# A change to a kernel

A Trainium2 kernel in raw Bass. Each change is traced through the code before it is run; then its result is given, and at the end why.

## The inputs

From the reference program:

~~~python
D_MODEL = 1024
BATCH = 1
SEQ = 256
DEPTH = 2
MLA_HEADS = 16
MLA_Q_RANK = 384
MLA_KV_RANK = 256
MLA_NOPE = 64
MLA_ROPE = 32
MLA_QK = MLA_NOPE + MLA_ROPE
MLA_V = 64
ROPE_THETA = 10000.0
Q_BLOCK = 128
GLA_HEADS = 4
GLA_DK = D_MODEL // 2 // GLA_HEADS
GLA_DV = D_MODEL // GLA_HEADS
GLA_GATE_RANK = 16
GLA_TAU = 16.0
GLA_CHUNK = 64
PEER_HEADS = 8
PEER_NKEYS = 128
PEER_EXPERTS = PEER_NKEYS * PEER_NKEYS
PEER_QDIM = 128
PEER_HALF = PEER_QDIM // 2
PEER_TOPK = 16
PEER_BLOCK = 128
NORM_EPS = 1e-6
N_MLA = (DEPTH + 1) // 2
N_GLA = DEPTH // 2
DEPTH_2 = 1
CHUNK = 64
D_CONV = 1024
CONV_WIDTH = 3
HEAD_DIM = 64
N_HEADS = 16
D_ATT = N_HEADS * HEAD_DIM
N_GROUPS = 4
EXPERTS_PER_GROUP = 8
N_EXPERTS = N_GROUPS * EXPERTS_PER_GROUP
TOP_K = 2
D_EXPERT = 512
MOE_BLOCK = 256
EPS = 1e-6
SPLITS = (D_CONV, D_CONV, D_CONV, D_ATT, D_ATT, D_ATT, N_HEADS, D_MODEL, D_MODEL)
D_IN_PROJ = sum(SPLITS)
_drawn_inputs = setup_inputs
def setup_inputs(seed=0):
    out = dict(first_inputs(seed))
    for name, value in second_inputs(seed + 1).items():
        if name != "x":
            out[name + "_2"] = value
    return out
def setup_inputs(seed=0):
    import zlib
    import numpy as np
    out = dict(_drawn_inputs(seed))
    spreads = {}
    factors = {'gla_b_g': 3.02, 'conv_b_2': 4.092, 'norm_final_g_2': 2.881}
    for name, (base, spread) in spreads.items():
        noise = np.random.default_rng([zlib.crc32(name.encode()), seed]).standard_normal(out[name].shape)
        drawn = base * np.exp(spread * noise) if base else spread * noise
        out[name] = __import__('jax').numpy.asarray(drawn.astype(out[name].dtype))
    for name, factor in factors.items():
        out[name] = (out[name] * factor).astype(out[name].dtype)
    return out
~~~

## The kernel

This version passes the check below. Parts that the changes do not touch are left out, as marked.

~~~python
import numpy as np
import concourse.bass as bass
from concourse import mybir
from contextlib import ExitStack
P = 128
S, D = 256, 1024
NT = S // P
KD = D // P
BANK = 512
EPS = 1e-6
NEG = -1e30
QR, KVR, ROPE, NOPE, DV = 384, 256, 32, 64, 64
H, QK = 16, NOPE + ROPE
HALF = ROPE // 2
GH, GDK, GDV, GR, CH = 4, 128, 256, 16, 64
# ... lines 16 to 20 left out
FH, FD = 16, 64
# ... lines 22 to 24 left out
GANG = P // SLOTS
QUADS = NE // GANG
PLACES = 8
NW, PIECE = 5, 2048
RU, RV = 9, 9
# ... lines 30 to 32 left out
NU = 4 * P
# ... lines 34 to 56 left out
def stage_jobs(stage, v):
# ... lines 58 to 67 left out
        return ["x0", "x1", "q0", "q1"] + [f"s{i}" for i in range(4)]
    if stage == "gla":
        return ["x0", "x1", "q", "k", "v0", "v1", "r0", "r1", "low", "gate", "kd", "at", "kv00", "kv01", "kv10",
                "kv11", "o0", "o1", "oT0", "oT1", "out0", "out1"]
    if stage == "mixa":
        return ["x00", "x01"]
# ... lines 74 to 80 stand in the diff
def attention_order(t):
    return [f"m{t}_{g}" for g in range(H // 2)]
def stage_steps(kind, stage, v):
    if kind == "dve":
        if stage == "mla":
            if v:
                return attention_order(1) + ["n1", "resid"]
            return (["xn", "cos_arg", "later_xn", "later_cos_arg", "lat", "qn", "kn", "later_lat"] + attention_order(0)
                    + ["n0", "later_qn", "resid"])
        if stage == "route":
            return (["xn", "later_kn", "shift0", "ready0"] if v == 0 else ["xn"]) + ["shift", "ready"]
        if stage == "gla":
            return ["xn", "abs", "b", "qd", "kd", "at", "state1", "on", "state2", "resid"]
# ... lines 94 to 100 stand in the diff
    if stage == "mla":
        return ([] if v else ["trig", "later_trig"]) + [f"e{v}_{g}" for g in range(H // 2)]
    if stage == "route":
        return ["exp0", "exp"] if v == 0 else ["exp"]
    if stage == "gla":
# ... lines 106 to 113 left out
    for key in STAGES:
# ... lines 115 to 122 left out
def banks():
    bank_of, before, used = {}, {}, [0] * NB
    for job, n in JOB.items():
        bank = min(range(stage_banks(*job[:2])), key=lambda b: used[b])
# ... lines 127 to 129 left out
BANK_OF, BANK_BEFORE = banks()
# ... lines 131 to 154 left out
def gather_order():
    order, n = [("u", n) for n in range(RU)] + [("v", n) for n in range(RV)], RV
    for m in range(RU, NU):
        order.append(("u", m))
        while n < NU and n + v_ahead(n) <= m:
            order.append(("v", n))
            n += 1
    return order + [("v", m) for m in range(n, NU)]
def row_targets():
    out, n = [0] * len(JOB), 0
    for g, beside in enumerate(BESIDE):
        n = g * P + LAG + 1 if g else 0
        for key in ([("route", 0)] if g == 0 else []) + beside:
            more = stage_rows(*key)
            for name in stage_jobs(*key):
                n += more.get(name, 0)
# ... lines 171 to 173 left out
SHARED = [NU - 1 - 2 * i for i in reversed(range(6))]
def summed(n):
    return n - sum(m < n for m in SHARED)
class Rows:
# ... lines 178 to 190 left out
    def close(self, g):
        self.until((g + 1) * P + LAG + (1 if g < 3 else 0))
def stage_pieces(stage, v):
# ... lines 194 to 208 left out
    if stage == "mix":
        out = []
        out += two("w_in_2", ["v01", "v11"], 5 * D)
        out.append(("w_in_2", 6 * D, FH, "f"))
        for m, c in (("cc", 1), ("cu", 2), ("cb", 0), ("q", 3), ("k", 4)):
            out += two("w_in_2", [f"{m}1", f"{m}3"], c * D)
        for m, c in (("gc", 6), ("ga", 7)):
            out += two("w_in_2", [f"{m}1", f"{m}3"], c * D + FH)
# ... lines 217 to 224 left out
PIECES = [(key, half) for key in STAGES for piece in stage_pieces(*key) for half in halves(*piece)]
def build(nc, a, out):
# ... lines 227 to 230 left out
    with ctx:
# ... lines 232 to 236 left out
        ident = sb("ident", [P, P])
        mask = sb("mask", [P, 2 * P])
        zeros, causal = mask[:, 0:P], mask[:, P:2 * P]
        ones = sb("ones", [P, P])
        before = sb("before", [P, P])
# ... lines 242 to 254 left out
        b_forget = sb("b_forget", [FH, 1])
        small = sb("small", [P, 256])
        rows = sb("rows", [P, (RU + RV) * D + NW * PIECE])
        ring = rows[:, (RU + RV) * D:].rearrange("p (s n) -> p s n", s=NW)
        u_rows = rows[:, 0:RU * D].rearrange("p (r d) -> p r d", r=RU)
        v_rows = rows[:, RU * D:(RU + RV) * D].rearrange("p (r d) -> p r d", r=RV)
        kept = sb("kept", [P, 6144])
        work = sb("work", [P, 8960])
# ... lines 263 to 270 left out
        def carve(region, at, *shape):
            n = int(np.prod(shape))
            v = region[:, at:at + n]
            if len(shape) == 2:
                v = v.rearrange("p (a b) -> p a b", a=shape[0])
            if len(shape) == 3:
                v = v.rearrange("p (a b c) -> p a b c", a=shape[0], b=shape[1])
            return v
# ... lines 279 to 291 left out
        l_xn, l_xT = carve(rows, 0, D), carve(rows, D, KD, P)
        l_q, l_lat, l_k = carve(rows, 0, H, QK), carve(rows, 2048, QR + KVR + ROPE), carve(rows, 2720, H, QK)
        l_cT = carve(rows, 4256, 5, P)
        p_down, p_out = carve(rows, 4256, KD, QR + KVR + ROPE), carve(rows, 9632, KD, D)
# ... lines 296 to 325 left out
        x_q, x_k = carve(work, 4112, KD, S), carve(work, 6160, KD, S)
        x_v = carve(rows, 8192, NT, D)
        x_oT = carve(rows, 10240, KD, S)
        x_cum, x_f = diag[:, 2:4, :].rearrange("p a b -> p (a b)"), carve(kept, 3072, S)
        x_cc, x_cb = carve(rows, 0, KD, S), carve(rows, 2048, KD, S)
# ... lines 331 to 337 stand in the diff
        x_out = [carve(work, 6144, D), carve(work, 4096, D)]
        hn = carve(work, 0, NT, D)
        e_xT = carve(work, 2048, KD, P)
        e_X = carve(work, 3072, 2, D)
        e_P = carve(work, 5120, NT, P)
# ... lines 343 to 377 left out
        filled = sem("filled")
        emptied = sem("emptied")
# ... lines 380 to 386 left out
        v_used = sem("v_used")
# ... lines 388 to 413 left out
        def heads_of(g):
            return [4 * (g // 2) + g % 2, 4 * (g // 2) + g % 2 + 2]
# ... lines 416 to 418 left out
        def piece_source(what, c0, n, k0, kn):
            if what[:-1].endswith("_gain"):
                return a[what.split("_")[0] + "_norm_g"][int(what[-1]):int(what[-1]) + 1, :].to_broadcast([P, D])
            if what == "mix_gain":
                return a["norm_mix_g_2"].to_broadcast([P, D])
# ... lines 424 to 426 left out
            if w is None:
# ... lines 428 to 436 left out
        def e_place(at):
            return (rows[:, 12288:16384], rows[:, 16384:20480], rows[:, 4096:8192], kept[:, 0:4096],
                    rows[:, 20480:24576], rows[:, 24576:28672], rows[:, 0:4096], rows[:, 8192:12288])[at % PLACES]
# ... lines 440 to 442 left out
        def e_here(eng, r, i, odd, m):
            for e in range(GANG):
                at = 3 * GANG * odd + GANG * m + e
                half = r * QUADS // 2 + i
                eng.wait_ge(e_w[at % PLACES], 16 * (3 * half + at // PLACES + 1))
        def load_matrix(eng, i, odd, m, e, cs=slice(0, None), here=None):
            w = (a["w_e_gate_2"], a["w_e_up_2"], a["w_e_down_2"])[m]
            src = w[bass.ds(GANG * (2 * i + odd) + e, 1), :, :].rearrange("e (p k) n -> p (e k) n", p=P)
            at = 3 * GANG * odd + GANG * m + e
            eng.dma_start(e_matrix(odd, m, e)[:, :, cs], src[:, :, cs]).then_inc(here or e_w[at % PLACES], 16)
        @block.sync
        def _(sp):
# ... lines 455 to 457 left out
            sp.dma_start(px[:, 1, :], a["attn_norm_g"][0:1, :].to_broadcast([P, D])).then_inc(first_gain_here, 16)
# ... lines 459 to 462 left out
            for n, (key, (what, c0, cols, last, k0, kn)) in enumerate(PIECES):
                if key == ("mix", 0) and PIECES[n - 1][0] != key:
                    sp.wait_ge(u_used, NU)
# ... lines 466 to 469 left out
                if n == NW - 1:
                    for i in range(2):
                        first_weight(p_out, a["mla_w_o"], i * KD // 2, (i + 1) * KD // 2).then_inc(out_here[i], 16)
                    sp.dma_start(e_rgain.unsqueeze(2), a["norm_ffn_g_2"].rearrange("o (k p) -> p k o", p=P), allow_slow_non_contiguous=True).then_inc(e_given, 16)
# ... lines 474 to 482 left out
            def load_four(r, i, odd):
                n = r * QUADS + 2 * i + odd
                last_four = isinstance(n, int) and n == QUADS - 1
                if isinstance(n, int) and n == 0:
                    for e in (3, 0, 1, 2):
                        first_free(GANG + e)
                        load_matrix(sp, i, odd, 1, e)
                    sp.dma_start(fin_gain, a["norm_final_g_2"].to_broadcast([P, D])).then_inc(fin_ready, 16)
                else:
                    sp.wait_ge(e_gu_filled, 2 * n)
                    for e in range(GANG):
                        load_matrix(sp, i, odd, 0, e)
                    sp.wait_ge(e_y_filled, 2 * n)
                    for e in range(GANG):
                        load_matrix(sp, i, odd, 1, e)
                sp.wait_ge(e_gu_filled, 2 * n + 1)
                if last_four:
                    for e in range(GANG):
                        load_matrix(sp, i, odd, 2, e, slice(0, BANK), e_half)
                for e in range(GANG):
                    load_matrix(sp, i, odd, 2, e, slice(BANK if last_four else 0, None))
# ... lines 504 to 521 left out
        def _(pool):
            pool.memset(ident[:], 0.0)
            pool.memset(causal, 0.0)
            pool.memset(ones[:], 1.0)
# ... lines 526 to 532 left out
            pool.affine_select(out=ident[:], in_=ident[:], compare_op=ALU.not_equal, fill=1.0, base=0,
                               pattern=[[-1, P]], channel_multiplier=1)
            pool.affine_select(out=causal, in_=causal, compare_op=ALU.is_ge, fill=-NEG, base=0,
# ... lines 536 to 538 left out
            second = rows[:, 0:CH]
            pool.affine_select(out=chunk_causal[:], in_=chunk_causal[:], compare_op=ALU.is_ge, fill=0.0, base=0,
                               pattern=[[1, CH]], channel_multiplier=-1)
            pool.affine_select(out=second, in_=ones[:, 0:CH], compare_op=ALU.is_ge, fill=0.0, base=CH,
# ... lines 543 to 560 left out
            def fetch_v(n):
# ... lines 562 to 564 left out
                elif n >= RV:
                    pool.wait_ge(v_used, summed(n - RV + 1))
# ... lines 567 to 577 left out
        def _(dve):
            links = [0]
            def link(ins):
                links[0] += 1
                ins.then_inc(dve_link, 1)
                dve.wait_ge(dve_link, links[0])
            def V(name, key):
                dve.sem_inc(dve_step, 1)
                done_names.append(key + (name,))
# ... lines 587 to 589 left out
            def got(key, name):
                last_got[0] = JOB[key + (name,)]
                rows_done.upto(last_got[0] - 1)
                dve.wait_ge(emptied, last_got[0])
# ... lines 594 to 602 left out
            def inverse_root(s, n):
                y, half = small[:, 80:80 + n], small[:, 100:100 + n]
                link(V_.tensor_scalar(half.bitcast(i32), s.bitcast(i32), 1, None, ALU.logical_shift_right))
                link(V_.tensor_scalar(y.bitcast(i32), half.bitcast(i32), -1.0, float(0x5f3759df), ALU.mult, ALU.add))
                for i in range(3):
                    link(V_.scalar_tensor_tensor(half, y, -0.5, y, ALU.mult, ALU.mult))
                    link(V_.tensor_tensor(half, half, s, ALU.mult))
                    link(V_.scalar_tensor_tensor(s if i == 2 else y, half, 1.5, y, ALU.add, ALU.mult))
            def norm(src, dst, gain):
                link(V_.tensor_tensor_reduce(out=dst, in0=src, in1=src, scale=1.0, scalar=0.0, op0=ALU.mult,
                                             op1=ALU.add, accum_out=small[:, 0:1]))
                rstd(0, 1, D)
                link(V_.scalar_tensor_tensor(dst, src, small[:, 0:1], gain, ALU.mult, ALU.mult))
            piece = [0]
            def gain_piece():
                n = next(i for i in range(piece[0], len(PIECES)) if "gain" in PIECES[i][1][0])
# ... lines 619 to 625 stand in the diff
                    low = small[:, 8 + 2 * (g % 2):10 + 2 * (g % 2)]
                    rows_done.upto(JOB[key + (f"S{t}_{g}",)] - 1)
                    if g >= 2:
# ... lines 629 to 636 stand in the diff
                    if g == divide_0_behind:
                        divide(key, 0, x_o[0])
            def divide(key, t, o):
                got(key, f"O{t}_7")
                den = small[:, 128 + H * t:128 + H * (t + 1)]
                o3 = o.rearrange("p (h d) -> p h d", h=H)
                link(V_.reciprocal(den, den))
                link(V_.tensor_tensor(o3, o3, den.unsqueeze(2).to_broadcast([P, H, DV]), ALU.mult))
# ... lines 645 to 664 left out
            def latents(lat, unread):
                for c, (o, n) in enumerate(((0, QR), (QR, KVR))):
                    last = V_.tensor_tensor_reduce(out=unread[:, o:o + n], in0=lat[:, o:o + n], in1=lat[:, o:o + n],
                                                   scale=1.0 / n, scalar=0.0, op0=ALU.mult, op1=ALU.add,
# ... lines 669 to 675 left out
            def key_rope(t, lat):
                rope, kr, kr_sum = lat[:, QR + KVR:], m_kr, small[:, 44:45]
                link(V_.tensor_tensor_reduce(out=kr, in0=rope, in1=rope, scale=1.0, scalar=0.0, op0=ALU.mult,
# ... lines 679 to 686 left out
                V_.tensor_tensor(kr[:, 0:HALF], m_krt[:, 0, :], m_krt[:, 1, :], ALU.subtract)
                link(V_.tensor_tensor(kr[:, HALF:], m_krt[:, 2, :], m_krt[:, 3, :], ALU.add))
            def query_norm(t, q):
# ... lines 690 to 693 left out
                link(V_.tensor_tensor(q, q, ss.unsqueeze(2).to_broadcast([P, H, QK]), ALU.mult))
                link(V_.tensor_tensor(q, q, qn_gain[:].unsqueeze(1).to_broadcast([P, H, QK]), ALU.mult))
                x1, x2 = q[:, :, NOPE:NOPE + HALF], q[:, :, NOPE + HALF:QK]
                sin, cos = (m_trig[t][:, j, :].unsqueeze(1).to_broadcast([P, H, HALF]) for j in (2, 3))
# ... lines 698 to 701 left out
                V_.tensor_tensor(x1, rope[:, 0], rope[:, 1], ALU.subtract)
                link(V_.tensor_tensor(x2, rope[:, 2], rope[:, 3], ALU.add))
            def key_norm(k, unread):
# ... lines 705 to 709 left out
                V_.tensor_tensor(k_nope, k_nope, ss.unsqueeze(2).to_broadcast([P, H, NOPE]), ALU.mult)
                link(V_.tensor_tensor(k[:, :, NOPE:QK], kr.unsqueeze(1).to_broadcast([P, H, ROPE]),
                                      ss.unsqueeze(2).to_broadcast([P, H, ROPE]), ALU.mult))
            def mla(t):
                key = ("mla", t)
                if t == 0:
# ... lines 716 to 743 left out
                    attend(key, 0, m_S, float(QK) ** -0.5)
# ... lines 745 to 750 left out
                else:
                    attend(key, 1, m_S, float(QK) ** -0.5)
# ... lines 753 to 775 left out
            def choose(key, first, end, ru, rp, gates, picks):
# ... lines 777 to 794 left out
                for dst, rows_of, n in ((wide, slice(0, WIDE), PK), (narrow, slice(WIDE, PK), NARROW)):
                    full = list(dst.shape)
                    last = V_.tensor_tensor(dst, val[:, :, 0, rows_of].unsqueeze(3).to_broadcast(full),
                                            val[:, :, 1, 0:n].unsqueeze(2).to_broadcast(full), ALU.add)
# ... lines 799 to 803 left out
                link(V_.tensor_tensor(gt, r_best[:, heads], r_best[:, heads, 0:1].to_broadcast([P, n_heads, PK]), ALU.subtract))
# ... lines 805 to 816 left out
                link(V_.tensor_tensor(sel[:, 1, :], digit[:, 2, :], digit[:, 3, :], ALU.subtract))
                idf = r_idf.rearrange("p (h c) k -> p h c k", c=2)[:, heads]
                ranks = ((slice(0, 8), 8), (slice(8, PK), PK))
                for c in range(2):
                    ab = sel[:, c, :].rearrange("p (h k) -> p h k", h=n_heads)
                    got_ab = ab_of[:, c, :].rearrange("p (h k) -> p h k", h=n_heads)
                    for ks, n in ranks:
                        full = [P, n_heads, 8, n]
                        last = V_.tensor_tensor(t4[:, :, ks, 0:n], ab[:, :, ks].unsqueeze(3).to_broadcast(full),
                                                iota16[:, 0:n].unsqueeze(1).unsqueeze(1).to_broadcast(full), ALU.is_equal)
                    link(last)
                    rows_after(FIRST_STEPS + 1 + 3 * c, 17 + 3 * c, 22)
                    for ks, n in ranks:
                        last = V_.tensor_tensor(t4[:, :, ks, 0:n], t4[:, :, ks, 0:n],
                                                idf[:, :, c, 0:n].unsqueeze(2).to_broadcast([P, n_heads, 8, n]), ALU.mult)
# ... lines 832 to 846 left out
                link(V_.tensor_tensor(gt, gt, den.unsqueeze(2).to_broadcast([P, n_heads, PK]), ALU.mult))
                V("ready0" if early else "ready", key)
            def row(n):
                if n >= P + LAG and (n - LAG) % P == 0:
                    add_experts((n - LAG) // P - 1)
                if n < NU:
# ... lines 853 to 861 left out
                    V_.tensor_tensor_reduce(out=u, in0=u, in1=tokens, scale=1.0, scalar=0.0, op0=ALU.mult,
                                            op1=ALU.add, accum_out=hid[:, r:r + 1]).then_inc(u_used, 1)
                n -= LAG - LEAD - BLK
                if n >= BLK and n % BLK == 0 and n <= NU:
# ... lines 866 to 869 left out
                    if n < NU:
                        return
                    dve.wait_ge(wgt_ready, NU // BLK)
# ... lines 873 to 878 left out
            def add_experts(g):
                t = g % 2
                dve.wait_ge(v_used, summed((g + 1) * P))
# ... lines 882 to 886 left out
            def gla(t):
# ... lines 888 to 894 left out
                V("abs", key)
                part(2, 8)
                dve.wait_ge(act_step, STEP["act"][key + ("ln",)])
                link(V_.scalar_tensor_tensor(g_z, g_z, 0.0, g_e, ALU.min, ALU.subtract))
                link(V_.tensor_scalar(g_z, g_z, 1.0 / TAU, None, ALU.mult))
                for hh in range(GH):
                    for c in range(2):
                        cs = slice(c * CH, (c + 1) * CH)
                        last = V_.tensor_tensor_scan(g_b[:, hh, cs], ones[:, 0:CH], g_z[:, hh, cs], 0.0, ALU.mult, ALU.add)
# ... lines 904 to 915 left out
                link(V_.scalar_tensor_tensor(g_at, g_at, 3e38, chunk_causal[:].unsqueeze(1).to_broadcast([P, GH, CH]),
# ... lines 917 to 920 left out
                for hh in range(GH):
                    last = V_.scalar_tensor_tensor(g_mid[:, hh, :], g_state[:, hh, :], g_eb[:, hh, CH - 1:CH], kv[0][:, hh, :],
# ... lines 923 to 935 left out
                link(V_.tensor_tensor(o3, o3, ss.unsqueeze(2).to_broadcast([P, GH, GDV]), ALU.mult))
                link(V_.tensor_tensor(o3, o3, on_gain[:].unsqueeze(1).to_broadcast([P, GH, GDV]), ALU.mult))
# ... lines 938 to 940 left out
                for hh in range(GH):
                    last = V_.scalar_tensor_tensor(g_state[:, hh, :], g_mid[:, hh, :], g_eb[:, hh, P - 1:P], kv[1][:, hh, :],
# ... lines 943 to 953 left out
            def mix(v):
                key = ("mix", 0)
                got(("mixa", 0), "x01")
                norm(h[:, 1, :], x_xn, mix_gain[0])
                V("xn1", key)
                got(key, "f")
                link(V_.scalar_tensor_tensor(x_nf_(), x_f[0:FH], -1.0, x_f[0:FH], ALU.mult, ALU.max))
# ... lines 961 to 969 stand in the diff
                link(V_.tensor_tensor(x_z[:, :, 2:], x_cc, x_cu, ALU.mult))
                for c in range(KD):
                    link(V_.tensor_scalar(x_cc[:, c, :], x_z[:, c, 0:S], conv_w[:, 0, c:c + 1], conv_b[:, c:c + 1], ALU.mult, ALU.add))
                    for i in (1, 2):
                        link(V_.scalar_tensor_tensor(x_cc[:, c, :], x_z[:, c, i:i + S], conv_w[:, i, c:c + 1], x_cc[:, c, :],
                                                     ALU.mult, ALU.add))
# ... lines 976 to 988 stand in the diff
                link(V_.tensor_tensor(x_yc, x_yc, x_gc, ALU.mult))
                for i in range(4):
                    got(key, f"ya{i}")
                    cs = slice(2 * i, 2 * i + 2)
                    link(V_.tensor_tensor(x_ya[:, cs, :], x_ya[:, cs, :], x_ga[:, cs, :], ALU.mult))
# ... lines 994 to 997 left out
                link(V_.tensor_tensor(e_router, e_router, e_rgain.unsqueeze(2).to_broadcast([P, KD, NG + NE]), ALU.mult))
# ... lines 999 to 1006 left out
            def inverse_rms(t):
                link(V_.tensor_tensor_reduce(out=hn[:, t, :], in0=h[:, t, :], in1=h[:, t, :], scale=1.0, scalar=0.0,
# ... lines 1009 to 1014 left out
            def x_nf_():
                return x_xn[0:FH, 0:S]
            def moe(v):
# ... lines 1018 to 1027 left out
                iota8 = iota16[:, 0:8].unsqueeze(1).to_broadcast([P, NT, 8])
                at = e_tmp[:, 0, 0:16].bitcast(u32).rearrange("p (t e) -> p t e", t=NT)
                atf = e_tmp[:, 0, 16:32].rearrange("p (t e) -> p t e", t=NT)
                def each(col):
                    return col.to_broadcast([P, NT, 8])
# ... lines 1033 to 1043 left out
                link(V_.tensor_tensor(e_le, le, oh.unsqueeze(3).to_broadcast([P, NT, NG, EPG]), ALU.mult))
# ... lines 1045 to 1050 left out
                def in_group(dst, x):
                    full = [P, NT, NG, EPG]
                    link(V_.tensor_tensor(dst.rearrange("p t (g e) -> p t g e", g=NG), x.unsqueeze(2).to_broadcast(full),
                                          oh.unsqueeze(3).to_broadcast(full), ALU.mult))
# ... lines 1055 to 1057 left out
                V_.tensor_tensor(g4, g4, e_gtop[:, :, 0:1].to_broadcast([P, NT, NG]), ALU.subtract)
                link(V_.tensor_tensor(e2[:, :, 1:2], e2[:, :, 1:2], e2[:, :, 0:1], ALU.subtract))
# ... lines 1060 to 1062 left out
                V("xn1", key)
# ... lines 1064 to 1066 left out
                def counts_and_weights():
# ... lines 1068 to 1076 left out
                    V_.tensor_tensor(a8, a8, each(sm.unsqueeze(2)), ALU.mult)
                    link(V_.tensor_tensor(den, sm, e2[:, :, 1:2].rearrange("p t o -> p (t o)"), ALU.mult))
                    link(V_.tensor_tensor(x8, x8, each(den.unsqueeze(2)), ALU.mult))
                    link(V_.tensor_tensor(w8, a8, x8, ALU.add))
                    in_group(e_W, w8)
                def four(r, i, odd):
# ... lines 1083 to 1089 left out
                    slot = e_iota[:, r * SLOTS:(r + 1) * SLOTS].unsqueeze(1).unsqueeze(1).to_broadcast(full)
                    pick = e_P.rearrange("p t (e s) -> p t e s", e=GANG)
                    made = V_.tensor_tensor(pick, slot, rk[:, :, cs].unsqueeze(3).to_broadcast(full), ALU.is_equal)
# ... lines 1093 to 1096 left out
                    V_.tensor_tensor(e_Pw.rearrange("p t (e s) -> p t e s", e=GANG), pick,
                                     e_W[:, :, cs].unsqueeze(3).to_broadcast(full), ALU.mult).then_inc(e_P_ready, 1)
# ... lines 1099 to 1121 left out
                link(V_.tensor_tensor_reduce(out=e_out[:, 1, :], in0=h[:, 1, :], in1=h[:, 1, :], scale=1.0, scalar=0.0, op0=ALU.mult,
# ... lines 1123 to 1133 left out
            for g, beside in enumerate(BESIDE):
                for stage, v in beside:
                    run[stage](v)
                rows_done.close(g)
# ... lines 1138 to 1142 left out
        def _(act):
            A_ = nc.scalar
            done_jobs, done_steps, links = [], [], [0]
            def empty(key, name, *moves):
                act.wait_ge(filled, JOB[key + (name,)])
                for dst, src, func, scale, bias in moves:
                    last = A_.activation(dst, src, func, scale=scale, bias=bias) if bias is not None else \
                        A_.activation(dst, src, func, scale=scale)
# ... lines 1151 to 1154 left out
            def table_for(func):
                A_.activation(small[:, 200:201], ones[:, 0:1], func)
            def copy(key, name, dst, cols=None, scale=1.0, func=ACT.Copy, parts=P):
                src = job_bank(key, name)
                if cols is not None:
                    src = src[:, 0:cols]
                src = src[0:parts]
                n = len(dst.shape)
                if n == 3:
                    src = src.rearrange("p (a b) -> p a b", a=dst.shape[1])
                empty(key, name, (dst, src, func, scale, None))
# ... lines 1166 to 1170 left out
            def link(ins):
                links[0] += 1
                ins.then_inc(act_link, 1)
                act.wait_ge(act_link, links[0])
            def attend(key, t, Sb, pT, o, other=lambda g: None):
                w = (t + 1) * P
                def exps(g):
                    seen(key, f"m{t}_{g}")
                    for e in range(2):
                        s = Sb[:, g % 2, e * w:(e + 1) * w]
                        den = 128 + H * t + heads_of(g)[e]
                        low = 8 + 2 * (g % 2) + e
                        last = A_.activation(s, s, ACT.Exp, scale=-1.0, bias=small[:, low:low + 1], accum_out=small[:, den:den + 1])
                        if e == 0:
                            last.then_inc(emptied, 1)
                            done_jobs.append(key + (f"S{t}_{g}",))
                    A(f"e{t}_{g}", key, last)
                    rows_done.upto(JOB[key + (f"S{t}_{g}",)])
                exps(0)
                exps(1)
                other(-1)
                for g in range(H // 2):
                    copy(key, f"T{t}_{g}", pT[:, g % 2, 0:2 * w], 2 * w)
                    if g + 2 < H // 2:
                        exps(g + 2)
                    other(g)
                    h0, h1 = heads_of(g)
                    copy(key, f"O{t}_{g}", o.rearrange("p (h d) -> p h d", h=H)[:, h0:h1 + 1:2, :], P)
# ... lines 1199 to 1201 left out
            def mla(t):
# ... lines 1203 to 1214 left out
                def later(g):
# ... lines 1216 to 1222 left out
                if t == 0:
# ... lines 1224 to 1247 left out
                    attend(key, 0, m_S, m_pT, m_o, later)
                    keys_values("later_kv", 3, l_k, 1)
                else:
                    attend(key, 1, m_S, m_pT, l_o)
# ... lines 1252 to 1292 left out
            def row(n):
                if n >= BLK and n % BLK == 0 and n <= NU:
# ... lines 1295 to 1299 left out
                if 0 <= n < NU:
# ... lines 1301 to 1304 left out
                    at = summed(n)
                    if at >= DIAGS:
                        act.wait_ge(v_used, at - DIAGS + 1)
                    A_.activation(diag[:, at % DIAGS, :], ident[:], ACT.Copy, scale=wgt[:, n % P:n % P + 1]).then_inc(diag_ready, 1)
            rows_done = Rows(row)
            def gla(t):
# ... lines 1311 to 1313 left out
                copy(key, "q", g_qT, scale=float(GDK) ** -0.5)
# ... lines 1315 to 1322 left out
                seen(key, "abs")
                last = A_.activation(g_e, g_e, ACT.Exp, scale=-1.0)
                A("exp", key, last)
                act.wait_ge(act_step, STEP["act"][key + ("exp",)])
                A("ln", key, A_.activation(g_e, g_e, ACT.Ln, bias=1.0))
# ... lines 1328 to 1330 left out
                A("eb", key, A_.activation(g_enb, g_b, ACT.Exp, scale=-1.0))
                rows_done.part(JOB[key + ("gate",)], 5, 8)
                for hh in range(GH):
                    for c in range(2):
                        cs = slice(c * CH, (c + 1) * CH)
                        last = A_.activation(g_kd[:, hh, cs], g_b[:, hh, cs], ACT.Exp, scale=-1.0,
                                             bias=g_b[:, hh, (c + 1) * CH - 1:(c + 1) * CH])
# ... lines 1338 to 1350 left out
            def mixa(v):
                for i in range(2):
                    copy(("mixa", 0), f"x0{i}", x_xT[:, 4 * i:4 * i + 4, 0:P])
            def mix(v):
                key = ("mix", 0)
# ... lines 1356 to 1361 stand in the diff
                    copy(key, f"x1{i}", x_xT[:, 4 * i:4 * i + 4, P:S])
                for i in range(2):
                    values(i, 1)
                empty(key, "f", (x_f[0:FH], job_bank(key, "f")[0:FH, 0:S], ACT.Identity, 1.0, b_forget[:, :]))
                def four(m, dst, **how):
# ... lines 1367 to 1369 left out
                seen(key, "abs")
                nf = x_xn[0:FH, 0:S]
                A("exp", key, A_.activation(nf, nf, ACT.Exp, scale=-1.0))
                act.wait_ge(act_step, STEP["act"][key + ("exp",)])
                A("ln", key, A_.activation(nf, nf, ACT.Ln, bias=1.0))
                four("cu", x_cu)
# ... lines 1376 to 1383 stand in the diff
                    copy(key, f"oT{t}_{i}", x_oT[:, 4 * i:4 * i + 4, t * P:(t + 1) * P])
                def conv_out(i):
                    seen(key, "convy")
                    quarter("yc", i, x_yc)
                def between(t, g):
# ... lines 1389 to 1391 left out
                    elif name in ("yc0", "yc1"):
                        conv_out(int(name[2]))
                    elif name:
                        quarter(name[:2], int(name[2]), x_gc if name[:2] == "gc" else x_ga)
                for t in range(NT):
# ... lines 1397 to 1403 stand in the diff
                conv_out(2)
                for i in range(2):
                    turned(1, i)
                conv_out(3)
                four("ya", x_ya)
                seen(key, "m3")
                for e in range(1, GANG):
                    load_matrix(act, 0, 0, 0, e)
# ... lines 1412 to 1467 left out
            for dst, src in ((lat_gain[:, 0:QR], a["mla_g_q_lat"].to_broadcast([P, QR])),
                             (lat_gain[:, QR:], a["mla_g_kv_lat"].to_broadcast([P, KVR])),
                             (qn_gain[:, :], a["mla_g_qn"].to_broadcast([P, QK])),
                             (kn_gain[:, :], a["mla_g_kn"].to_broadcast([P, QK])),
                             (on_gain[:, :], a["gla_g_on"].to_broadcast([P, GDV])),
# ... lines 1473 to 1484 left out
            for g, beside in enumerate(BESIDE):
                for stage, v in beside:
                    run[stage](v)
                rows_done.close(g)
# ... lines 1489 to 1493 left out
        def _(pe):
            mm, tp = nc.tensor.matmul, nc.tensor.transpose
            done_jobs, piece = [], [0]
            def idle(n):
                for _ in range(n):
                    mm(psum[:, 7, 0:2 * P], ones[:], mask[:], start=True, stop=True)
            def seen(key, name):
                pe.wait_ge(dve_step, STEP["dve"][key + (name,)])
            def got(key, name):
                pe.wait_ge(emptied, JOB[key + (name,)])
            def open_bank(key, name):
                n = JOB[key + (name,)]
                if BANK_BEFORE[n]:
                    pe.wait_ge(emptied, BANK_BEFORE[n])
                return job_bank(key, name)
            def close(key, name, last):
                last.then_inc(filled, 1)
                done_jobs.append(key + (name,))
                rows_done.upto(JOB[key + (name,)])
# ... lines 1513 to 1529 left out
            def transposes(key, name, sources):
                bank, at = open_bank(key, name), 0
                for s in sources:
                    parts, n = s.shape[1], s.shape[0]
                    last = tp(bank[0:parts, at:at + n], s, ident[0:n, 0:n])
                    at += n
                close(key, name, last)
            def chunks(x, i):
                return [x[:, c * P:(c + 1) * P] for c in range(4 * i, 4 * i + 4)]
            def project(key, name, lhs, rhs, kn, cols):
                bank = open_bank(key, name)
                for k in range(kn):
                    last = mm(bank[:, 0:cols], lhs(k), rhs(k), start=k == 0, stop=k == kn - 1)
                close(key, name, last)
            def project_T(key, name, w, cols, x, n):
                bank = open_bank(key, name)
                for i, c0 in enumerate(cols):
                    for k in range(KD):
                        last = mm(bank[:, i * n:(i + 1) * n], w.at(k)[:, c0:c0 + P], x[:, k, :], start=k == 0, stop=k == KD - 1)
                close(key, name, last)
            def attend(key, t, score, Sb, pT, vals, other=lambda g: None):
                w = (t + 1) * P
                def scores(g):
                    bank = open_bank(key, f"S{t}_{g}")
                    last = score(g, [bank[:, e * w:(e + 1) * w] for e in range(2)], w)
                    close(key, f"S{t}_{g}", last)
                scores(0)
                scores(1)
                other(-1)
                for g in range(H // 2):
                    pe.wait_ge(act_step, STEP["act"][key + (f"e{t}_{g}",)])
                    transposes(key, f"T{t}_{g}", [Sb[:, g % 2, c * P:(c + 1) * P] for c in range(2 * (t + 1))])
                    if g + 2 < H // 2:
                        scores(g + 2)
                    other(g)
                    got(key, f"T{t}_{g}")
                    bank = open_bank(key, f"O{t}_{g}")
                    for e in range(2):
                        for kt in range(t + 1):
                            c = e * (t + 1) + kt
                            last = mm(bank[:, e * DV:(e + 1) * DV], pT[:, g % 2, c * P:(c + 1) * P], vals(kt, heads_of(g)[e]),
                                      start=kt == 0, stop=kt == t)
                    close(key, f"O{t}_{g}", last)
# ... lines 1573 to 1576 left out
            def mla(t):
                key = ("mla", t)
                held = []
                def down(name, i, x):
                    c0, cols = ((0, BANK), (BANK, QR + KVR + ROPE - BANK))[i]
                    bank = open_bank(key, name)
                    for k in range(KD):
# ... lines 1584 to 1586 left out
                        last = mm(bank[:, 0:cols], x[:, k, :], p_down[:, k, c0:c0 + cols], start=k == 0, stop=k == KD - 1)
                    close(key, name, last)
# ... lines 1589 to 1597 left out
                def turned_heads(name, i, x):
                    transposes(key, f"{name}{i}", [x[:, hh, :] for hh in range(4 * i, 4 * i + 4)])
                def later(g):
# ... lines 1601 to 1611 left out
                def score(g, banks, w):
                    for e in range(2):
                        hh = heads_of(g)[e]
                        q = m_qT[0:QK, hh, :] if t == 0 else l_qT[hh // 8][0:QK, hh % 8, :]
                        last = mm(banks[e], q, k_T[0:QK, hh, 0:w], start=True, stop=True)
                    return last
                def values(kt, hh):
                    return k_V[:, kt, hh * DV:(hh + 1) * DV]
                if t == 0:
# ... lines 1621 to 1652 left out
                    attend(key, 0, score, m_S, m_pT, values, later)
                    keys_values("later_kv", 3, l_cT)
                else:
                    got(("route", 0), "later_kT3")
                    attend(key, 1, score, m_S, m_pT, values)
# ... lines 1658 to 1672 left out
            def route(v):
# ... lines 1674 to 1683 left out
                def scores(i):
                    bank = open_bank(key, f"s{i}")
                    for j in range(4):
                        hh, c = 4 * (i // 2) + j, i % 2
                        half = slice(c * 64, (c + 1) * 64)
                        last = mm(bank[:, j * P:(j + 1) * P], r_qT[half, hh, :], sub_keys[half, v // 2, :], start=True, stop=True)
                    close(key, f"s{i}", last)
                if v == 0:
# ... lines 1692 to 1697 left out
                    for i in range(4):
                        transposes(key, f"later_kT{i}", [l_k[:, hh, :] for hh in range(4 * i, 4 * i + 4)])
# ... lines 1700 to 1705 left out
            def row(n):
# ... lines 1707 to 1714 left out
                at = summed(n)
                pe.wait_ge(v_here[n % RV], 16 * (n // RV + 1))
                pe.wait_ge(diag_ready, at + 1)
                for c in range(2):
                    last = mm(psum[:, 6 + c, :], diag[:, at % DIAGS, :], v_rows[:, n % RV, c * BANK:(c + 1) * BANK],
                              start=r == 0, stop=summed(n + 1) == summed((g + 1) * P))
                last.then_inc(v_used, 1)
            rows_done = Rows(row)
            def gla(t):
# ... lines 1724 to 1733 left out
                w, bank = Weight(), open_bank(key, "low")
                for k in range(KD):
                    last = mm(bank[0:GR, 0:P], w.at(k), xT[:, k, :], start=k == 0, stop=k == KD - 1)
                close(key, "low", last)
                got(key, "low")
                bank = open_bank(key, "gate")
                for hh in range(GH):
                    last = mm(bank[:, hh * P:(hh + 1) * P], w_g2[:, hh * GDK:(hh + 1) * GDK], g_low[0:GR, :], start=True, stop=True)
                close(key, "gate", last)
                seen(key, "kd")
                transposes(key, "kd", [g_kd[:, hh, :] for hh in range(GH)])
                bank = open_bank(key, "at")
                for hh in range(GH):
                    for c in range(2):
                        cs = slice(c * CH, (c + 1) * CH)
                        last = mm(bank[cs, hh * CH:(hh + 1) * CH], g_enb[:, hh, cs], g_qT[:, hh, cs], start=True, stop=True)
                close(key, "at", last)
                got(key, "kd")
                for c in range(2):
                    cs = slice(c * CH, (c + 1) * CH)
                    for i in range(2):
                        bank = open_bank(key, f"kv{c}{i}")
                        for e in range(2):
                            hh = 2 * i + e
                            last = mm(bank[:, e * GDV:(e + 1) * GDV], g_kdn[cs, hh, :], g_v[cs, hh * GDV:(hh + 1) * GDV],
                                      start=True, stop=True)
                        close(key, f"kv{c}{i}", last)
                seen(key, "state1")
                for i in range(2):
                    bank = open_bank(key, f"o{i}")
                    for e in range(2):
                        hh = 2 * i + e
                        for c in range(2):
                            cs = slice(c * CH, (c + 1) * CH)
                            dst = bank[cs, e * GDV:(e + 1) * GDV]
                            mm(dst, g_at[cs, hh, :], g_v[cs, hh * GDV:(hh + 1) * GDV], start=True, stop=False)
                            last = mm(dst, g_qT[:, hh, cs], (g_state, g_mid)[c][:, hh, :], start=False, stop=True)
                    close(key, f"o{i}", last)
# ... lines 1772 to 1783 left out
            def mix(v):
# ... lines 1785 to 1798 left out
                def conv_out(i):
                    seen(key, "convy")
# ... lines 1801 to 1809 left out
                pe.wait_ge(u_used, NU)
                for i in range(2):
                    values(i, 0)
                seen(key, "xn1")
# ... lines 1814 to 1817 left out
                    values(i, 1)
                w, bank = Weight(), open_bank(key, "f")
                for k in range(KD):
                    last = mm(bank[0:FH, 0:S], w.at(k), x_xT[:, k, :], start=k == 0, stop=k == KD - 1)
                close(key, "f", last)
                for m in ("cc", "cu", "cb", "q", "k"):
# ... lines 1824 to 1840 stand in the diff
                conv_out(2)
                for i in range(2):
                    turned(1, i)
                conv_out(3)
                got(key, "oT1_1")
                for i in range(4):
                    quarter_T("ya", i, x_oT)
                ws = [Weight(), Weight()]
                def out(i, t):
                    bank = open_bank(key, f"o{i}{t}")
                    for k in range(KD):
                        if k % 2 == 0 and t == i == 0:
                            seen(key, f"m{k // 2}")
                        last = mm(bank, x_yc[:, k, t * P:(t + 1) * P], ws[i].at(k), start=k == 0, stop=k == KD - 1)
                    close(key, f"o{i}{t}", last)
# ... lines 1856 to 1867 left out
            def moe(v):
# ... lines 1869 to 1875 left out
                bank = open_bank(key, "rank")
                mm(bank[:, 0:NE], before[:], e_A[:, 0, :], start=True, stop=True)
                mm(bank[:, NE:2 * NE], ones[:], e_A[:, 0, :], start=True, stop=False)
                mm(bank[:, NE:2 * NE], before[:], e_A[:, 1, :], start=False, stop=True)
                mm(bank[:, 2 * NE:3 * NE], ones[:], e_A[:, 0, :], start=True, stop=False)
                close(key, "rank", mm(bank[:, 2 * NE:3 * NE], ones[:], e_A[:, 1, :], start=False, stop=True))
                got(key, "rank")
                def four(r, i, odd):
# ... lines 1884 to 1889 left out
                    for q in range(2):
                        for c in range(4):
                            for t in range(NT):
                                ch = 4 * q + c
                                last = mm(psum[:, 4 + q, c * P:(c + 1) * P], hn[:, t, ch * P:(ch + 1) * P], e_P[:, t, :],
                                          start=t == 0, stop=t == NT - 1)
                        last.then_inc(e_X_filled, 1)
                    for m in range(2):
                        e_here(pe, r, i, odd, m)
                        for k in range(KD):
                            if m == 0 and k % 4 == 0:
                                pe.wait_ge(e_X_read, 2 * n + k // 4 + 1)
                            for e in range(GANG):
                                cs = slice(e * SLOTS, (e + 1) * SLOTS)
                                last = mm(psum[cs, 6 + m, :], e_xT[:, k, cs], e_matrix(odd, m, e)[:, k, :],
# ... lines 1905 to 1907 left out
                    for t in range(NT):
                        last = tp(psum[:, 4, t * P:(t + 1) * P], e_Pw[:, t, :], ident[:])
                    last.then_inc(e_turned, 1)
                    pe.wait_ge(e_act_ready, n + 1)
                    for j in range(F // P):
                        last = tp(psum[:, 6, j * P:(j + 1) * P], e_act[:, j * P:(j + 1) * P], ident[:])
# ... lines 1914 to 1919 left out
                    for c in range(2):
                        if last_four and c == 1:
                            e_here(pe, r, i, odd, 2)
                        for j in range(F // P):
                            for e in range(GANG):
                                cs = slice(e * SLOTS, (e + 1) * SLOTS)
                                last = mm(psum[cs, 4 + c, :], e_actT[:, j, cs], e_matrix(odd, 2, e)[:, j, c * BANK:(c + 1) * BANK],
                                          start=j == 0, stop=j == F // P - 1)
                        last.then_inc(e_y_filled, 1)
                    for c in range(2):
                        pe.wait_ge(e_y_read, 2 * n + c + 1)
                        for t in range(NT):
                            last = mm(psum[:, 2 * t + c, :], e_PwT[:, t, :], e_y[:, c * BANK:(c + 1) * BANK],
# ... lines 1933 to 1950 left out
            for g, beside in enumerate(BESIDE):
                for stage, v in beside:
                    run[stage](v)
                rows_done.close(g)
# ... lines 1955 to 1994 left out
~~~

## The check

Each version is built for the chip and then run in the instruction-level simulator with its race detector on. The run must end, and the outputs must be finite and agree with the reference within bounds. A version can fail by a data race, a semaphore race, a deadlock, NaN or inf, wrong values, a read of memory that it has not written, or a refusal by the build. The simulator fills memory that was never written with NaN and refuses most reads of bytes that still belong to an earlier tile.

## Change 1, to the kernel above

~~~diff
--- before.py
+++ after.py
@@ -74,7 +74,6 @@
     if stage == "mix":
         return (["v00", "v10", "x10", "x11", "v01", "v11"]
                 + ["f"] + [f"{m}{i}" for m in ("cc", "cu", "cb", "q", "k") for i in range(4)]
-                + [f"fb{i}" for i in range(H // 2)]
                 + attention_jobs(0, BETWEEN[0]) + attention_jobs(1, BETWEEN[1])
                 + ["yc2"] + turned_jobs(1) + ["yc3"] + [f"ya{i}" for i in range(4)] + ["o00", "o10", "o01", "x00", "x01", "o11", "r0"])
     return ["x10", "x11", "r1", "rank"]
@@ -94,7 +93,7 @@
         if stage == "mixa":
             return ["xn0"]
         if stage == "mix":
-            return (["xn1", "abs", "cum", "convy", "bias"] + attention_order(0) + attention_order(1)[:4] + ["n0"]
+            return (["xn1", "abs", "cum", "convy"] + attention_order(0) + attention_order(1)[:4] + ["n0"]
                     + attention_order(1)[4:] + ["n1"] + [f"m{i}" for i in range(4)]
                     + ["router", "resid0", "rstd0", "xn0"])
         return ["resid1", "rstd1", "picked", "shift", "xn1", "keys", "sum0"]
@@ -331,7 +330,6 @@
         x_cu = carve(rows, 4096, KD, S)
         x_gc, x_ga = x_cu, carve(kept, 0, KD, S)
         x_S, x_pT = (px[:, i, :].rearrange("p (a b) -> p a b", a=2) for i in range(2))
-        x_bias = [carve(rows, 6144, H, P), carve(rows, 12288, H, S)]
         x_o = [carve(kept, 3328 + t * D, D) for t in range(NT)]
         x_xn = carve(kept, 2048, D)
         x_yc, x_ya = x_cc, x_xT
@@ -619,7 +617,7 @@
                 piece[0] = n + 1
                 dve.wait_ge(weights[n % NW], 16 * (n // NW + 1))
                 return piece_view(n)
-            def attend(key, t, Sb, scale, bias=None, divide_0_behind=None):
+            def attend(key, t, Sb, scale, divide_0_behind=None):
                 w = (t + 1) * P
                 for g in range(H // 2):
                     s = Sb[:, g % 2, 0:2 * w].rearrange("p (a w) -> p a w", a=2)
@@ -629,8 +627,7 @@
                         dve.wait_ge(filled, JOB[key + (f"T{t}_{g - 2}",)])
                     dve.wait_ge(filled, JOB[key + (f"S{t}_{g}",)])
                     bank = job_bank(key, f"S{t}_{g}")[:, 0:2 * w].rearrange("p (a w) -> p a w", a=2)
-                    h0, h1 = heads_of(g)
-                    more = mask[:, 2 * P - w:].unsqueeze(1).to_broadcast([P, 2, w]) if bias is None else bias[:, h0:h1 + 1:2, :]
+                    more = mask[:, 2 * P - w:].unsqueeze(1).to_broadcast([P, 2, w])
                     link(V_.scalar_tensor_tensor(s, bank, -scale, more, ALU.mult, ALU.add))
                     link(V_.tensor_reduce(low, s, X, ALU.min))
                     V(f"m{t}_{g}", key)
@@ -961,9 +958,9 @@
                 V("abs", key)
                 act_got(key, "ln", "f")
                 link(V_.scalar_tensor_tensor(x_f[0:FH], x_f[0:FH], 0.0, x_nf_(), ALU.min, ALU.subtract))
-                link(V_.tensor_tensor_scan(x_cum[0:FH, 0:P], ones[0:FH, :], x_f[0:FH, 0:P], 0.0, ALU.mult, ALU.add))
+                link(V_.tensor_tensor_scan(x_cum[0:FH, 0:P], ones[0:FH, :], x_f[0:FH, 0:P], 0.0, ALU.mult, ALU.subtract))
                 link(V_.tensor_tensor_scan(x_cum[0:FH, P:S], ones[0:FH, :], x_f[0:FH, P:S], x_cum[0:FH, P - 1:P],
-                                           ALU.mult, ALU.add))
+                                           ALU.mult, ALU.subtract))
                 V("cum", key)
                 V_.memset(x_z[:, :, 0:2], 0.0)
                 got(key, "cu3")
@@ -976,13 +973,8 @@
                 got(key, "cb3")
                 link(V_.tensor_tensor(x_cb, x_cb, x_cc, ALU.mult))
                 V("convy", key)
-                got(key, f"fb{H // 2 - 1}")
-                later = causal.unsqueeze(1).to_broadcast([P, H, P])
-                V_.tensor_tensor(x_bias[0], x_bias[1][:, :, 0:P], later, ALU.add)
-                link(V_.tensor_tensor(x_bias[1][:, :, P:S], x_bias[1][:, :, P:S], later, ALU.add))
-                V("bias", key)
-                attend(key, 0, x_S, 1.0, x_bias[0])
-                attend(key, 1, x_S, 1.0, x_bias[1], divide_0_behind=3)
+                attend(key, 0, x_S, 1.0)
+                attend(key, 1, x_S, 1.0, divide_0_behind=3)
                 divide(key, 1, x_o[1])
                 got(key, "yc3")
                 dve.wait_ge(act_step, STEP["act"][key + ("sig",)])
@@ -1356,6 +1348,8 @@
                 def values(i, t):
                     copy(key, f"v{i}{t}", x_v[:, t, i * BANK:(i + 1) * BANK])
                 act.wait_ge(v_taken, len(SHARED))
+                act.wait_ge(v_used, summed(NU))
+                load_matrix(act, 0, 0, 0, 0)
                 for i in range(2):
                     values(i, 0)
                 for i in range(2):
@@ -1376,8 +1370,6 @@
                 four("cb", x_cb)
                 four("q", x_q, scale=FD ** -0.5)
                 four("k", x_k)
-                for i in range(H // 2):
-                    copy(key, f"fb{i}", x_bias[1][:, 2 * i:2 * i + 2, :])
                 def quarter(m, i, dst):
                     copy(key, f"{m}{i}", dst[:, 2 * i:2 * i + 2, :])
                 def turned(t, i):
@@ -1397,7 +1389,6 @@
                     attend(key, t, x_S, x_pT, x_o[t], lambda g: between(t, g))
                 act.dma_start(e_router, a["w_router"].rearrange("(k p) n -> p k n", p=P)).then_inc(e_given, 16)
                 act.dma_start(e_gain, a["norm_ffn_g_2"].to_broadcast([P, D])).then_inc(e_given, 16)
-                load_matrix(act, 0, 0, 0, 0)
                 act.wait_ge(emptied, JOB[key + ("ga3",)])
                 A_.activation(x_gc, x_gc, ACT.Sigmoid)
                 A("sig", key, A_.activation(x_ga, x_ga, ACT.Sigmoid))
@@ -1824,17 +1815,14 @@
                     for i in range(4):
                         quarter_T(m, i, x_xT)
                 seen(key, "cum")
-                for i in range(H // 2):
-                    bank = open_bank(key, f"fb{i}")
-                    for e in range(2):
-                        pick = ident[0:FH, 2 * i + e:2 * i + e + 1].to_broadcast([FH, P])
-                        last = mm(bank[:, e * S:(e + 1) * S], pick, x_cum[0:FH, :], start=True, stop=True)
-                    close(key, f"fb{i}", last)
+                got(key, "k3")
                 for t in range(NT):
                     def score(g, banks, w):
                         for e, hh in enumerate(heads_of(g)):
                             half = slice(hh % 2 * FD, (hh % 2 + 1) * FD)
-                            last = mm(banks[e], x_q[half, hh // 2, t * P:(t + 1) * P], x_k[half, hh // 2, 0:w], start=True, stop=True)
+                            mm(banks[e], x_q[half, hh // 2, t * P:(t + 1) * P], x_k[half, hh // 2, 0:w], start=True, stop=False)
+                            pick = ident[0:FH, hh:hh + 1].to_broadcast([FH, P])
+                            last = mm(banks[e], pick, x_cum[0:FH, 0:w], start=False, stop=True)
                         return last
                     attend(key, t, score, x_S, x_pT, lambda kt, hh: x_v[:, kt, hh * FD:(hh + 1) * FD],
                            lambda g: between(t, g))
~~~

### Trace

1. Hunks in order.
- `stage_jobs`: eight `fb` jobs leave `mix`, so JOB numbers and PSUM banks shift.
- `stage_steps`: `bias` leaves the DVE list.
- Views: `x_bias` goes (rows 6144..8192 and 12288..16384).
- DVE `attend`: the `bias` argument goes, and `more` is always the mask.
- Scans: `x_cum` is built with `ALU.subtract`.
- DVE `mix`: the `fb7` wait, the two bias adds and `V("bias")` go.
- ACT `mix`: `act.wait_ge(v_used, summed(NU))` and `load_matrix(act, 0, 0, 0, 0)` move to the start. The `fb` copies and the old load go.
- PE `mix`: `fb` matmuls go, `got(key, "k3")` comes in, and each score becomes two accumulating matmuls.

2. Are the signs right? Before, DVE formed s = -score + cum_k + causal, and ACT took `ACT.Exp, scale=-1.0`, so the logit was score - cum_k.
The scan now gives state = 1*state - f: -f0, then -(f0+f1), and at column 127 -cum[127]. The second scan starts from `x_cum[0:FH, P - 1:P]`, already negative, and continues to column 255.
The bank then holds q·k - cum_k. With -scale = -1, s = -q·k + cum_k + mask. That is the same value, and the q scale `FD ** -0.5` still sits in the `four("q", ...)` copy.

3. Does the mask match? For t=0, w=128 and `mask[:, 128:]` is `causal`. For t=1, w=256 and the slice is `zeros, causal`, which is what `x_bias[1]` had: no mask on keys 0..127, causal on 128..255. Broadcast to [P,2,w] it matches the bank view, 256 columns at t=0 and 512 at t=1. MLA already uses the written mask in this form. The DVE op has one PSUM tensor input, which is legal.

4. PSUM groups. For g=0 the heads are 0 and 2, for g=1 they are 1 and 3, for g=7 they are 13 and 15. Head 0 runs start=True, stop=False, then the pick with start=False on the same columns: the first sets the bits, the second adds.
Head 2's start then clears the whole bank's bits. Does head 0 lose anything? No: its second matmul has already been issued, matmuls complete in program order, and bits are cleared, not data. At t=1 the two outputs are 256 columns each, 2048 bytes together, exactly one bank.

5. Pick operand: `ident[0:FH, hh:hh + 1].to_broadcast([FH, P])` gives a 16x128 stationary operand with ones in row hh, so every query row receives x_cum[hh, k]. Both operands start at partition 0 with K=16. For hh=15 column 15 is inside ident. The old `fb` matmul used the same kind of operand, on data written before `seen(key, "cum")`.

6. Row tiles. For odd heads q and k lie on partitions 64..127, while the pick lies on 0..15, and both write the same bank in all quadrants. Can they overlap? The Trainium skill's PSUM page says two TensorE writes from different row tiles of one tiling mode into one bank × quadrant collide, and its quoted guide asks software to keep row tiles apart.
Here K=64 is a 64-row tile at 64 and K=16 fits a 32-row tile at 0, so the sizes, and by inference the modes, differ. Within one score job no two writes of equal tile size have a different row start: `heads_of` gives one parity per job, and both picks start at row 0; a later job in the same bank first waits in `open_bank`. GLA's `o` accumulation also mixes a 64-row operand at 64 with a 128-row one, but those rows overlap, so it does not settle this case. The skill does not say whether unequal modes are serialised. This stays a real doubt, the strongest one.

7. Who orders x_q and x_k before the first score? The old path waited through later jobs. Now `got(key, "k3")` waits for `emptied` at k3's number. ACT empties jobs in order and q precedes k, so the q copies are covered. x_cum is covered by `seen(key, "cum")`.

8. x_cum lives longer: `diag[:, 2:4, :]` is read until score 7 of t=1. Who writes diag in that span? Row activations write it, for n < NU. `row_targets` spreads rows only over route 0 and the BESIDE stages. DVE `mix` norms h[:,1] without an add, so the last expert sum is finished earlier, which places all rows before mix. The printed mix code writes nothing else in diag.

9. Early weight load. Job at=0 goes to place 0, `rows[:, 12288:16384]`. v_rows starts at 9216, so this is slots 3 to 6. Live mix buffers are x_cc 0..2048, x_cb ..4096, x_cu ..6144, x_v 8192..10240 and x_oT 10240..12288; none reaches 12288, and the ring starts at 18432. The visible x_q and x_k are in `work`. Removing `x_bias[1]` is what frees the place.
Last readers of the slots: SHARED is 501, 503, 505, 507, 509, 511, in slots 6, 8, 1, 3, 5, 7. `act.wait_ge(v_taken, len(SHARED))` covers 501, 507 and 509. The rest are read by PE, whose `last.then_inc(v_used, 1)` reaches summed(512) = 512 - 6 = 506, the new wait. A late gather cannot follow, since each gathered row is consumed before those counts.

10. Can ACT hang on 506? PE needs `diag_ready` from ACT for each row; by step 8 ACT has issued those before mix. DVE's `add_experts(3)` needs the same count of 506, so it is reachable. PE row matmuls also precede PE's mix values.
`e_w[0]` still receives one first increment of 16, met by `e_here` at 16*(0+0+1); the old load is removed, so there is no double count. The e=1..3 loads stay behind `seen(key, "m3")`.

11. Removed waits. DVE's `got` on fb7 stood before its first write of x_S. Now `dve.wait_ge(filled, JOB[S0_0])` stands there, and PE fills S0_0 only after k3 is emptied, so earlier PE and ACT readers are behind. The gate copies into x_gc = x_cu come from `other(-1)` onwards, after ACT has seen m0_1, which DVE issues after `convy`; the DVE reads of x_cu are over.

12. Job and step bookkeeping. Program order on PE is k3, S0_0, S0_1, matching the list without fb, and `open_bank` takes `BANK_BEFORE` from the recomputed map. ACT's first exp of each pair increments `emptied` after DVE has read the bank. Steps go cum, convy, m0_0 on both lists. Whether an unprinted line, such as `first_free`, names fb or bias cannot be seen.

13. Weighing. Values, masks, counts and regions close. The riskiest new access is the DMA into rows 12288..16384, closed by `act.wait_ge(v_used, summed(NU))` together with the `v_taken` wait. What remains open is the row-tile pair of odd heads, which would show as a PSUM conflict (B); the unequal tile sizes speak against it. The forecast is a pass with that reservation.

Verdict before the run: it passes the check (chance of passing: 70 in 100).

### Result

The version passed the check. It also gave the right result on a Trainium2 chip.

## Why change 1 passed

A near version failed with a data race:

~~~text
RaceCondition: Single-core race (core 0)
READ(work) without proper synchronization with prior op WRITE(work) which is Activation instruction #848, but this READ is only synchronized with Activation instructions through #847.
Prior Instruction I-11302 : ACT Activation wait:S[filled]>=200 out=[dt.float32@work_set+6160:[[8960, 128], [1, 512]]] in=[dt.float32@psum_set+512:[[4096, 128], [1, 512]], 0, 1, 0] func=ActivationFunctionType.Copy  update:S[emptied]++1
[cut]
~~~

From that version to this one:

~~~diff
--- before.py
+++ after.py
@@ -1816,4 +1816,5 @@
                         quarter_T(m, i, x_xT)
                 seen(key, "cum")
+                got(key, "k3")
                 for t in range(NT):
                     def score(g, banks, w):
~~~

The easiest place to break was the order between ACT's copies into `x_k` and PE's first score. In the old code the eight `fb` jobs stood between `k3` and `S0_0`. The first score's `open_bank` then likely waited for an `fb` job, which ACT emptied after all k copies. With those jobs gone, `open_bank` waits only for `BANK_BEFORE`, the last job in that one bank, and `seen(key, "cum")` is a DVE step reached before the k copies matter. The new `got(key, "k3")` closes this: ACT empties jobs in order, so `emptied` at k3's number covers k0 to k3 and q as well.

The near version drops only that line. Its message names a write of 512 columns at `work` 6160, the start of `x_k`, out of a PSUM bank: the `k0` copy, `filled` >= 200. The reader is synchronised only through #847, one Activation instruction short of it. The reader is not named; it is likely the first score matmul reading `x_k[half, hh // 2, 0:w]`. The deciding rule comes from code and message: a bank wait orders only the jobs up to that bank's previous one, not the SBUF operands that later jobs write.

The trace in hindsight. The forecast was right. Step 7 decided it, by `got(key, "k3")` and ACT's job order. It did not work out what would be left without that line, and step 13 called the weight DMA the riskiest access, although the near run shows the `k3` wait doing essential work. One detail of step 1 is false: it says that `act.wait_ge(v_used, summed(NU))` moves to the start of ACT's `mix`, but the diff removes no such line. Only the `load_matrix` call moves and the wait is new, as step 9 says. The verdict does not rest on it. The counts hold: slots 3 to 6, the six SHARED rows and their slots, 506 for `summed(NU)`, and one full 2048-byte bank at t=1. Step 6's doubt about row tiles of unequal size is settled for this kernel by the right result on the chip, not as a general rule. Step 8 rested partly on inference about left-out row code, and step 12 left `first_free` open; the pass shows no fault there.

To carry over. When a change removes jobs that stood between a producer's copies and their consumer, check whether the consumer's order came only from those jobs' bank waits, and look for an explicit wait on the last copy.
